# Sliding-window attention softmax: negated scores, min reduction, and the sink held as an extra score column

A Trainium2 kernel in raw Bass, reviewed for correctness before it was run.

## The reference

~~~python
import jax, jax.numpy as jnp
from jax import lax
import numpy as np
D_MODEL = 1024
BATCH = 1
SEQ = 2048
DEPTH = 2
CONV_WIDTH = 512
CONV_K = 3
POOL_WINDOWS = (2, 4, 8, 16)
POOL_WIDTH = 512
POOL_GROUP = POOL_WIDTH // len(POOL_WINDOWS)
EVEN_SIZES = (CONV_WIDTH, CONV_WIDTH, CONV_WIDTH, CONV_WIDTH, POOL_WIDTH, POOL_WIDTH)
EVEN_IN = sum(EVEN_SIZES)
EVEN_OUT = CONV_WIDTH + POOL_WIDTH
ATT_HEADS = 8
ATT_KV_HEADS = 2
ATT_HEAD_DIM = 64
ATT_WIDTH = ATT_HEADS * ATT_HEAD_DIM
ATT_KV_WIDTH = ATT_KV_HEADS * ATT_HEAD_DIM
WINDOW = 128
BLOCK = 128
MLSTM_HEADS = 4
MLSTM_QK_DIM = 64
MLSTM_V_DIM = 128
MLSTM_QK_WIDTH = MLSTM_HEADS * MLSTM_QK_DIM
MLSTM_WIDTH = MLSTM_HEADS * MLSTM_V_DIM
CHUNK = 64
ODD_SIZES = (ATT_WIDTH, ATT_KV_WIDTH, ATT_KV_WIDTH, ATT_WIDTH,
             MLSTM_QK_WIDTH, MLSTM_QK_WIDTH, MLSTM_WIDTH, MLSTM_HEADS, MLSTM_HEADS,
             MLSTM_WIDTH, MLSTM_WIDTH)
ODD_IN = sum(ODD_SIZES)
ODD_OUT = ATT_WIDTH + MLSTM_WIDTH
N_EVEN = (DEPTH + 1) // 2
N_ODD = DEPTH // 2
RMS_EPS = 1e-6
kernel_name = "hybrid_conv_pool_swa_mlstm_trunk"
def rmsnorm(x, g):
    xf = x.astype(jnp.float32)
    y = xf * lax.rsqrt(jnp.mean(xf * xf, axis=-1, keepdims=True) + RMS_EPS)
    return (y * g.astype(jnp.float32)).astype(x.dtype)
def split_cols(p, sizes):
    idx = np.cumsum(sizes)[:-1].tolist()
    return jnp.split(p, idx, axis=-1)
def alibi_slopes(n):
    return jnp.asarray([2.0 ** (-8.0 * (h + 1) / n) for h in range(n)], dtype=jnp.float32)
def short_conv_mixer(xa, bg, cg, conv_w):
    u = cg * xa
    y = lax.conv_general_dilated(
        u, conv_w[:, None, :].astype(u.dtype), window_strides=(1,),
        padding=[(CONV_K - 1, 0)], dimension_numbers=('NWC', 'WIO', 'NWC'),
        feature_group_count=u.shape[-1])
    return bg * y
def pool_mixer(u, pool_w, pool_scale):
    S = u.shape[1]
    t1 = jnp.arange(1, S + 1, dtype=jnp.float32)[None, :, None]
    outs = []
    for ug, w in zip(jnp.split(u, len(POOL_WINDOWS), axis=-1), POOL_WINDOWS):
        uf = ug.astype(jnp.float32)
        cs = jnp.cumsum(uf, axis=1)
        cs_lag = jnp.pad(cs, ((0, 0), (w, 0), (0, 0)))[:, :S]
        outs.append(((cs - cs_lag) / jnp.minimum(t1, float(w)) - uf).astype(u.dtype))
    d = jnp.stack(outs, axis=2)
    y = jnp.einsum('bsgc,gcd->bsgd', d, pool_w).reshape(u.shape)
    return y * pool_scale
def sliding_window_attention(q, k, v, sinks):
    B, S = q.shape[0], q.shape[1]
    NB = S // BLOCK
    R = ATT_HEADS // ATT_KV_HEADS
    qb = q.reshape(B, NB, BLOCK, ATT_KV_HEADS, R, ATT_HEAD_DIM)
    def with_prev(t):
        tb = t.reshape(B, NB, BLOCK, ATT_KV_HEADS, ATT_HEAD_DIM)
        prev = jnp.pad(tb, ((0, 0), (1, 0), (0, 0), (0, 0), (0, 0)))[:, :NB]
        return jnp.concatenate([prev, tb], axis=2)
    kk, vv = with_prev(k), with_prev(v)
    s = jnp.einsum('bnqgrd,bnkgd->bngrqk', qb, kk).astype(jnp.float32) * (ATT_HEAD_DIM ** -0.5)
    qi = jnp.arange(BLOCK)[:, None]
    kj = jnp.arange(2 * BLOCK)[None, :]
    dist = qi + BLOCK - kj
    in_window = (dist >= 0) & (dist < WINDOW)
    key_valid = (jnp.arange(NB)[:, None, None] > 0) | (kj >= BLOCK)[None]
    mask = in_window[None] & key_valid
    slopes = alibi_slopes(ATT_HEADS).reshape(ATT_KV_HEADS, R)
    s = s - slopes[:, :, None, None] * dist.astype(jnp.float32)
    s = jnp.where(mask[None, :, None, None], s, -jnp.inf)
    sink = jnp.broadcast_to(sinks.astype(jnp.float32).reshape(ATT_KV_HEADS, R)[:, :, None, None],
                            s.shape[:-1] + (1,))
    p = jax.nn.softmax(jnp.concatenate([s, sink], axis=-1), axis=-1)[..., :-1]
    o = jnp.einsum('bngrqk,bnkgd->bnqgrd', p.astype(vv.dtype), vv)
    return o.reshape(B, S, ATT_WIDTH)
def mlstm(q, k, v, i_pre, f_pre):
    B, S = q.shape[0], q.shape[1]
    H, L = MLSTM_HEADS, CHUNK
    NC = S // L
    f32 = jnp.float32
    def chunk(t):
        t = t.astype(f32).reshape((B, NC, L) + t.shape[2:])
        return jnp.moveaxis(t, 3, 1)
    qc = chunk(q) * (MLSTM_QK_DIM ** -0.5)
    kc, vc, ic = chunk(k), chunk(v), chunk(i_pre)
    b = jnp.cumsum(jax.nn.log_sigmoid(chunk(f_pre)), axis=-1)
    bL = b[..., -1]
    a = bL[..., None] - b + ic
    m_chunk = jnp.max(a, axis=-1)
    w = jnp.exp(a - m_chunk[..., None])
    Kc = jnp.einsum('bhcl,bhcld,bhcle->bhcde', w, kc, vc)
    Nc = jnp.einsum('bhcl,bhcld->bhcd', w, kc)
    def step(carry, inp):
        C, n, m = carry
        bL_c, m_c, K_c, N_c = inp
        m_new = jnp.maximum(bL_c + m, m_c)
        decay = jnp.exp(bL_c + m - m_new)
        sc = jnp.exp(m_c - m_new)
        C_new = decay[..., None, None] * C + sc[..., None, None] * K_c
        n_new = decay[..., None] * n + sc[..., None] * N_c
        return (C_new, n_new, m_new), (C, n, m)
    init = (jnp.zeros((B, H, MLSTM_QK_DIM, MLSTM_V_DIM), f32),
            jnp.zeros((B, H, MLSTM_QK_DIM), f32),
            jnp.zeros((B, H), f32))
    xs = (jnp.moveaxis(bL, 2, 0), jnp.moveaxis(m_chunk, 2, 0),
          jnp.moveaxis(Kc, 2, 0), jnp.moveaxis(Nc, 2, 0))
    _, (Cp, Np, Mp) = lax.scan(step, init, xs)
    Cp, Np, Mp = jnp.moveaxis(Cp, 0, 2), jnp.moveaxis(Np, 0, 2), jnp.moveaxis(Mp, 0, 2)
    g = b + Mp[..., None]
    Dm = b[..., :, None] - b[..., None, :] + ic[..., None, :]
    Dm = jnp.where(jnp.tril(jnp.ones((L, L), bool)), Dm, -jnp.inf)
    m_t = jnp.maximum(g, jnp.max(Dm, axis=-1))
    inter = jnp.exp(g - m_t)
    qk = jnp.einsum('bhcld,bhcsd->bhcls', qc, kc) * jnp.exp(Dm - m_t[..., None])
    num = inter[..., None] * jnp.einsum('bhcld,bhcde->bhcle', qc, Cp) + jnp.einsum('bhcls,bhcse->bhcle', qk, vc)
    den = inter * jnp.einsum('bhcld,bhcd->bhcl', qc, Np) + jnp.sum(qk, axis=-1)
    h = num / jnp.maximum(jnp.abs(den), jnp.exp(-m_t))[..., None]
    h = jnp.moveaxis(h, 1, 3).reshape(B, S, MLSTM_WIDTH)
    return h
def even_layer(x, norm_g, w_in, conv_w, pool_w, pool_scale, w_out):
    h = rmsnorm(x, norm_g)
    xa, bg, cg, gate_a, u, gate_b = split_cols(h @ w_in, EVEN_SIZES)
    ya = short_conv_mixer(xa, bg, cg, conv_w) * jax.nn.silu(gate_a)
    yb = pool_mixer(u, pool_w, pool_scale) * jax.nn.silu(gate_b)
    return x + jnp.concatenate([ya, yb], axis=-1) @ w_out
def odd_layer(x, norm_g, w_in, i_bias, f_bias, sinks, w_out):
    B, S = x.shape[0], x.shape[1]
    h = rmsnorm(x, norm_g)
    (cq, ck, cv, gate_c, dq, dk, dv, di, df, do, gate_d) = split_cols(h @ w_in, ODD_SIZES)
    att = sliding_window_attention(
        cq.reshape(B, S, ATT_HEADS, ATT_HEAD_DIM),
        ck.reshape(B, S, ATT_KV_HEADS, ATT_HEAD_DIM),
        cv.reshape(B, S, ATT_KV_HEADS, ATT_HEAD_DIM), sinks)
    yc = att * jax.nn.silu(gate_c)
    mem = mlstm(dq.reshape(B, S, MLSTM_HEADS, MLSTM_QK_DIM),
                dk.reshape(B, S, MLSTM_HEADS, MLSTM_QK_DIM),
                dv.reshape(B, S, MLSTM_HEADS, MLSTM_V_DIM),
                di.astype(jnp.float32) + i_bias.astype(jnp.float32),
                df.astype(jnp.float32) + f_bias.astype(jnp.float32))
    yd = (mem * jax.nn.sigmoid(do.astype(jnp.float32))).astype(x.dtype) * jax.nn.silu(gate_d)
    return x + jnp.concatenate([yc, yd], axis=-1) @ w_out
def setup_inputs(seed: int = 0) -> dict:
    key = jax.random.key(seed)
    ks = jax.random.split(key, 16)
    nrm = jax.random.normal
    D = D_MODEL
    return {
        "x": nrm(ks[0], (BATCH, SEQ, D), jnp.float32),
        "even_norm": 1.0 + 0.02 * nrm(ks[1], (N_EVEN, D), jnp.float32),
        "even_w_in": nrm(ks[2], (N_EVEN, D, EVEN_IN), jnp.float32) * D ** -0.5,
        "even_conv_w": nrm(ks[3], (N_EVEN, CONV_K, CONV_WIDTH), jnp.float32) * CONV_K ** -0.5,
        "even_pool_w": nrm(ks[4], (N_EVEN, len(POOL_WINDOWS), POOL_GROUP, POOL_GROUP), jnp.float32) * POOL_GROUP ** -0.5,
        "even_pool_scale": 1.0 + 0.02 * nrm(ks[5], (N_EVEN, POOL_WIDTH), jnp.float32),
        "even_w_out": nrm(ks[6], (N_EVEN, EVEN_OUT, D), jnp.float32) * EVEN_OUT ** -0.5,
        "odd_norm": 1.0 + 0.02 * nrm(ks[7], (N_ODD, D), jnp.float32),
        "odd_w_in": nrm(ks[8], (N_ODD, D, ODD_IN), jnp.float32) * D ** -0.5,
        "odd_i_bias": 0.1 * nrm(ks[9], (N_ODD, MLSTM_HEADS), jnp.float32),
        "odd_f_bias": 3.0 + 0.1 * nrm(ks[10], (N_ODD, MLSTM_HEADS), jnp.float32),
        "odd_sinks": 0.1 * nrm(ks[11], (N_ODD, ATT_HEADS), jnp.float32),
        "odd_w_out": nrm(ks[12], (N_ODD, ODD_OUT, D), jnp.float32) * ODD_OUT ** -0.5,
        "final_norm": 1.0 + 0.02 * nrm(ks[13], (D,), jnp.float32),
    }
def reference(x, even_norm, even_w_in, even_conv_w, even_pool_w, even_pool_scale, even_w_out,
              odd_norm, odd_w_in, odd_i_bias, odd_f_bias, odd_sinks, odd_w_out, final_norm):
    for layer in range(DEPTH):
        j = layer // 2
        if layer % 2 == 0:
            x = even_layer(x, even_norm[j], even_w_in[j], even_conv_w[j], even_pool_w[j],
                           even_pool_scale[j], even_w_out[j])
        else:
            x = odd_layer(x, odd_norm[j], odd_w_in[j], odd_i_bias[j], odd_f_bias[j],
                          odd_sinks[j], odd_w_out[j])
    return rmsnorm(x, final_norm)
_drawn_inputs = setup_inputs
def setup_inputs(seed=0):
    import zlib
    import numpy as np
    out = dict(_drawn_inputs(seed))
    spreads = {}
    factors = {'even_pool_scale': 3.672, 'odd_i_bias': 4.489, 'odd_sinks': 53.5, 'final_norm': 7.532}
    for name, (base, spread) in spreads.items():
        noise = np.random.default_rng([zlib.crc32(name.encode()), seed]).standard_normal(out[name].shape)
        drawn = base * np.exp(spread * noise) if base else spread * noise
        out[name] = __import__('jax').numpy.asarray(drawn.astype(out[name].dtype))
    for name, factor in factors.items():
        out[name] = (out[name] * factor).astype(out[name].dtype)
    return out
~~~

## The kernel before

This version passed the check below.

Parts that the change does not touch are left out, as marked.

~~~python
from contextlib import ExitStack
import concourse.bass as bass
from concourse import mybir
F32 = mybir.dt.float32
F32R = mybir.dt.float32r
ALU = mybir.AluOpType
ACT = mybir.ActivationFunctionType
AX = mybir.AxisListType
P = 128
D = 1024
S = 2048
TB = 512
NB = S // TB
TT = TB // P
KT = D // P
HALF = D // 2
CONV = 512
GROUPS = 4
HEADS, KVH, HD = 8, 2, 64
MH, MD, ME = 4, 64, 128
EPS = 1e-6
MASKED = -1e30
QSCALE = 0.125
E_XA, E_BG, E_CG, E_GA, E_U, E_GB = (CONV * i for i in range(6))
O_CQ, O_CK, O_CV, O_GC, O_DQ, O_DK, O_DV, O_DI, O_DO = 0, 512, 640, 768, 1280, 1536, 1792, 2304, 2312
O_GD = O_DO + 512
U_CONV, U_POOL, U_EOUT = 0, 16, 24
U_DV, U_DK, U_DQ, U_CK, U_CV, U_CQ, U_DOGD, U_GC, U_OOUT = 32, 36, 38, 40, 41, 42, 46, 54, 58
UNITS = 66
HALVES = 2 * UNITS
EXTRA = 12
HALVES_OF = (HALVES,) + 3 * (HALVES + 2 * EXTRA,)
HALVES_TO = tuple(sum(HALVES_OF[:b]) for b in range(NB))
TILES_TO = (0, 15, 18, 21)
SPLIT_OUT = 1
RAW_AT, FIRST_SAVE, SAVE_GROUP, SAVED_AT = 78, 86, 10, 126
STAGES = 5
SLOTS0, SLOTS = 6, 6
OOUT_ORDER = (2, 3, 0, 1)
PIECES = 2 * TT
WARM = 24
POOL_SETUP = 50
CONSTS = 7
IDENT_STEPS = 2
VEC_SETUP = 8 + HEADS
T1, T3, T2, T4 = range(4)
PRODUCTS = P1, P2, P5, P6, P3, P4, P7 = range(7)
SUM1, SUM2, SUM4, SUM3 = range(4)
SUM_TILE = {SUM2: 0, SUM4: 1, SUM1: 2, SUM3: 3}
SUM_PLACE = {SUM3: 0, SUM4: 1, SUM1: 2, SUM2: 3}
ODD_BANK = (2, 0, 2, 0)
Q1, Q2, Q3, Q4, Q5, Q6, Q7 = range(7)
X_AT = 126
SPARE_AT, SPARES, KEY_AT = 2 * U_OOUT + EXTRA, 6, 47
ODD_ORDER = ((),) + 2 * ((Q2, Q4, Q1, Q5, Q6, Q7, Q3),) + ((Q4, Q1, Q6, Q7, Q5, Q2, Q3),)
ODD_SUM1, ODD_SUM2, ODD_SUM3, ODD_SUM4 = range(4)
NEXT_BANK = (0, 4, 0, 4)
LAST_SUMS = (ODD_SUM2, ODD_SUM3, ODD_SUM1, ODD_SUM4)
LAST_PARTS = {Q4: 2, Q1: 4, Q6: 10, Q7: 14, Q5: 18, Q2: 20, Q3: 22}
def trunk(nc, x, even_norm, even_w_in, even_conv_w, even_pool_w, even_pool_scale, even_w_out,
# ... lines 61 to 63 left out
    split_dram = nc.dram_tensor("split_weights", [HALVES, P, 2 * HALF], F32, kind="Internal").ap()
    combined_dram = nc.dram_tensor("combined_weights", [2, 4, 4, P, 2 * HALF], F32, kind="Internal").ap()
    rows_dram = nc.dram_tensor("gate_rows", [MH, 2, TB], F32, kind="Internal").ap()
# ... lines 67 to 144 left out
    with ctx:
        def sb(name, shape, dt=F32):
            return ctx.enter_context(nc.sbuf_tensor(name, shape, dt))
        def sem(name):
            return ctx.enter_context(nc.semaphore(name))
# ... lines 150 to 161 left out
        proj = sb("proj", [P, 8 * TB + MH * TT])
        work = sb("work", [P, 8 * TB])
        x_early = stages[:, 0:4, :].rearrange("p (t s) d -> p t (s d)", t=2)
        sums4 = res[:, :, :].rearrange("p k (s t) -> p k s t", s=4)
        total = [work[:, 2048 + 512 * i:2560 + 512 * i] for i in range(2)]
        q_att = [y_hi, y_lo]
        KW = P + TB
        keys = sb("keys", [P, 2, KVH, KW], F32R)
# ... lines 170 to 178 left out
        k_mem = proj[:, 2 * TB:4 * TB].rearrange("p (j t) -> p j t", j=2)
        v_mem = proj[:, 4 * TB:].rearrange("p (c h e) -> p c h e", c=TT, h=MH)
        PW = TB + 16
        distance, window = proj[:, 0:2 * P], proj[:, 2 * P:4 * P]
        temps = [[t[:, PW * i:PW * (i + 1)] for t in (work, proj)] for i in range(5)]
        conv_u, (conv_y, conv_c, conv_t, conv_g) = temps[0], [[t[:, 0:TB] for t in two] for two in temps[1:]]
        pool_u, pool_t, pool_g, pool_s, pool_d = temps
        pool_diff = [(pool_s, pool_d)[(g + 1) % 2][g % 2] for g in range(GROUPS)]
        xs = [work[:, D * i:D * i + D] for i in range(2)]
        scores = work[:, 0:4 * TB].rearrange("p (i k) -> p i k", i=8)
        p_hi, p_lo = y_hi[:, 6:8, :], y_lo[:, 6:8, :]
        low_rows = [work[0:HD, 4 * TB + TB * i:5 * TB + TB * i] for i in range(2)]
        row_bc = [work[:, 768 * i:768 * i + 512].rearrange("p (h t) -> p h t", h=MH) for i in range(2)]
        inter_bc = [work[:, 768 * i + 512:768 * i + 768].rearrange("p (h t) -> p h t", h=2) for i in range(2)]
        decay_w = work[:, 1536:2048].rearrange("p (h t) -> p h t", h=MH)
        k_wr = work[:, 2048:2304].rearrange("p (h t) -> p h t", h=MH)
        mem_tok = [work[:, 2304 + 512 * i:2816 + 512 * i].rearrange("p (h e) -> p h e", h=MH) for i in range(2)]
        q_plain = sb("q_plain", [P, MH, P])
        km_hi, km_lo = y_hi[:, 4:6, :], y_lo[:, 4:6, :]
        qp_hi, qp_lo = [t[:, 6, :].rearrange("p (h t) -> p h t", h=MH) for t in (y_hi, y_lo)]
        q_inter = sb("q_inter", [P, MH, P])
        k_hist = sb("k_hist", [P, P])
        v_att = sb("v_att", [P, TT + 1, KVH, 2 * HD], F32R)
        state = sb("state", [P, 2, ME + 1])
        bias = sb("bias", [P, HEADS, 2 * P])
        causal = sb("causal", [P, P])
        ident = sb("ident", [P, P])
        ones = sb("ones", [P, TT, MH, 1])
        conv_hist = sb("conv_hist", [P, 4, 2])
# ... lines 208 to 215 left out
        small = sb("small", [P, 8])
        first, power, eps = [small[:, i:i + 1] for i in range(3)]
        carry_m, carry_b = [small[0:MH, i:i + 1] for i in (3, 4)]
        gate_bias = small[0:32 + MH, 5:6]
        neg_sink = sb("neg_sink", [P, HEADS])
        wg_raw = res[:, 1, 0:KT * 2 * MH].rearrange("p (k c) -> p k c", k=KT)
        wg = sb("wg", [P, KT, P], F32R)
        ib, fb = gate_bias[0:MH, :], gate_bias[32:32 + MH, :]
        chunk_mask = mixed[0:MH, 7, :]
        gate_sum = work[0:32 + MH, 2304:2816]
        rows_t = work[0:64 + MH, 3328:3840]
        row_u, row_w, row_den = [rows_t[32 * i:32 * i + MH, :] for i in range(3)]
        row_t = mixed[0:MH, 4, :]
        row_c = mixed[0:MH, 5, :]
        row_m = mixed[0:MH, 6, :]
        cols = sb("cols", [P, 2, 3 * MH])
        den = sb("den", [P, 2, MH])
        sums = sb("sums", [P, 3, TT, 2])
        rs = sb("rs", [P, TT, 3])
        inv_sum = sb("inv_sum", [P, 4, 4])
        sm = sb("sm", [P, 2, 20])
        v_turn = sb("v_turn", [P, TT - 1, KVH, 2 * HD], F32R)
        norm_squares, end_squares = proj[:, 3072:3584], work[:, 3072:3584]
        cv_chan = mixed[:, 2, :]
        diff_hi, diff_lo = [[t[:, 4 + g, :] for g in range(GROUPS)] for t in (y_hi, y_lo)]
        v_diff, v_diff_lo = [mixed[:, i, :].rearrange("p (t g d) -> p t g d", t=TT, g=KVH) for i in range(2)]
        v_step = ((slice(0, 1), v_att[:, 0:1, :, :]), (slice(1, TT), v_turn[:, :, :, :]))
        step_of = (v_att[:, 0],) + tuple(v_turn[:, i] for i in range(TT - 1))
        gate_tanh = [proj[:, i * TB:(i + 1) * TB] for i in range(2)]
        gate_a, gate_b = proj[:, 2 * TB:3 * TB], proj[:, 3 * TB:4 * TB]
# ... lines 246 to 260 left out
        bank = [ctx.enter_context(nc.psum_tensor(f"bank{i}", [P, 512], F32)) for i in range(2)]
        pair_a = ctx.enter_context(nc.psum_tensor("pair_a", [P, 2, 512], F32))
        pair_b = ctx.enter_context(nc.psum_tensor("pair_b", [P, 2, 512], F32))
        pair_c = ctx.enter_context(nc.psum_tensor("pair_c", [P, 2, 512], F32))
        banks = [bank[0][:, :], bank[1][:, :], pair_a[:, 0, :], pair_a[:, 1, :],
                 pair_b[:, 0, :], pair_b[:, 1, :], pair_c[:, 0, :], pair_c[:, 1, :]]
        s_staged = [sem(f"staged{i}") for i in range(STAGES)]
        s_split = sem("split")
# ... lines 269 to 405 left out
        def _(sp):
            def stage_half(i):
                for src, parts, c, width in halves[i]:
                    dst = stage[i % STAGES][parts]
                    if c is not None:
                        dst = dst.rearrange("p (k c) -> p k c", k=4)[:, :, c:c + width]
                    sp.dma_start(dst, src).then_inc(s_staged[i % STAGES], 16)
            def load_half(n):
                sp.dma_start(places[place_of[n]].bitcast(F32), later[n]).then_inc(s_slot[place_of[n]], 16)
# ... lines 415 to 453 left out
            for b in range(1, NB):
                for i in range(HALVES_OF[b]):
# ... lines 456 to 482 left out
                    if i in (KEY_AT, SPARE_AT):
                        sp.wait_ge(s_half, HALVES + n)
                        opening = first_key[2 * (b - 1):2 * b] if i == KEY_AT else first_spare[SPARES * (b - 1):SPARES * b]
                        for first in opening:
                            load_half(first)
                    if n in follower:
                        sp.wait_ge(s_half, HALVES + n + 1)
# ... lines 490 to 493 left out
        def _(pool):
# ... lines 495 to 499 left out
            def sync():
                pool.wait_ge(s_pool, n[0])
            def select(tensor, compare, fill, base, pattern, multiplier):
                sync()
                step(g.affine_select(out=tensor, in_=tensor, compare_op=compare, fill=fill, base=base,
                                     pattern=pattern, channel_multiplier=multiplier))
            step(g.memset(ident[:, :], 0.0))
            select(ident[:, :], ALU.not_equal, 1.0, 0, [[-1, P]], 1)
            assert n[0] == IDENT_STEPS
            step(g.memset(power[:, :], -0.5))
            step(g.memset(eps[:, :], EPS))
            step(g.memset(causal[:, :], 0.0))
            select(causal[:, :], ALU.is_ge, MASKED, 0, [[1, P]], -1)
            step(g.iota(distance, pattern=[[-1, 2 * P]], base=P, channel_multiplier=1,
                        allow_small_or_imprecise_dtypes=True))
            step(g.memset(window, 0.0))
            select(window, ALU.is_ge, MASKED, P, [[-1, 2 * P]], 1)
            select(window, ALU.is_gt, MASKED, 0, [[1, 2 * P]], -1)
            for t in (wg[:, :, :].bitcast(F32), q_plain[:, :, :], q_inter[:, :, :],
                      k_hist[:, :], v_att[:, :, :, :].bitcast(F32), state[:, :, :], conv_hist[:, :, :], pool_hist[:, :, :],
                      carry_m[:, :], carry_b[:, :], work[:, 3328:3840]):
                step(g.memset(t, 0.0))
            step(g.memset(ones[:, :, :, :], 1.0))
            step(g.memset(first[:, :], MASKED))
            def root_of(count, ph, tt, half0, half1):
                o = rs[:, tt, ph:ph + 1]
                pool.wait_ge(s_sq, half0)
                g.tensor_tensor(o, sums[:, ph, tt, 0:1], eps[:, :], ALU.add).then_inc(s_first, 1)
                pool.wait_ge(s_first, count + 1)
                pool.wait_ge(s_sq, half1)
                g.tensor_tensor(o, o, sums[:, ph, tt, 1:2], ALU.add).then_inc(s_square_sum, 1)
                pool.wait_ge(s_square_sum, count + 1)
                g.tensor_tensor(o, o, power[:, :], ALU.pow).then_inc(s_root, 1)
# ... lines 533 to 664 left out
        def _(pe):
# ... lines 666 to 687 left out
            def body(b, opening, closing):
# ... lines 689 to 944 left out
                for tt in range(TT):
                    last = t.transpose(banks[2][:, tt * P:(tt + 1) * P], cv_chan[:, tt * P:(tt + 1) * P], ident[:, :])
                last.then_inc(s_cvt, 1)
                mem_b(1)
# ... lines 949 to 962 left out
                def att_a(p):
                    sbk, g = p // 2, p % 2
                    if p:
                        pe.wait_ge(s_att_added, b * 8 + p)
                    for j in range(4):
                        dst = pair_b[:, j // 2, 256 * (j % 2):256 * (j % 2) + 256]
                        qs, ks = q_att[g][:, j, sbk * P:(sbk + 1) * P], slice(sbk * P, (sbk + 2) * P)
                        t.matmul(dst, qs, k_hh[g][:, ks], start=True, stop=False)
                        last = t.matmul(dst, qs, k_ll[g][:, ks], start=False, stop=True)
                    last.then_inc(s_aa, 1)
                def att_b(p):
                    pe.wait_ge(s_att_scaled, b * 8 + p + 1)
                    if p >= 2:
                        pe.wait_ge(s_p_hi, b * 8 + p - 1)
                        pe.wait_ge(s_p_lo, b * 24 + 3 * (p - 2) + 2)
                    for j in range(4):
                        last = t.transpose(pair_c[:, p % 2, j * P:(j + 1) * P],
                                           scores[:, 4 * (p % 2) + j, 0:P], ident[:, :])
                    last.then_inc(s_ab, 1)
                def att_c(p):
                    sbk, g = p // 2, p % 2
                    pe.wait_ge(s_p_hi, b * 8 + p + 1)
                    pe.wait_ge(s_p_lo, b * 24 + 3 * p + 3)
                    if p == 0:
                        pe.wait_ge(s_v_step, b * 2 + 2)
                        pe.wait_ge(s_mem_out, b * 4 + 4)
                    elif p == 1:
# ... lines 990 to 1111 left out
        def _(act):
# ... lines 1113 to 1127 left out
            for tt in range(TT):
                act.sem_inc(s_store[tt], 1)
            def square(number, ph, src, tt, hf, row=None, opening=False):
                if number is not None:
                    act.wait_ge(s_sq, number)
                a.activation(norm_squares if opening or ph == 1 else end_squares, src[:, tt if row is None else row, hf * HALF:(hf + 1) * HALF], ACT.Square,
                             scale=float(D) ** -0.5, accum_out=sums[:, ph, tt, hf:hf + 1]).then_inc(s_sq, 1)
            def evacuate(count, tt, base=0, first_bank=None):
                bk = base + 2 * (tt % 2) if first_bank is None else first_bank
# ... lines 1137 to 1150 left out
            for dst, src in consts:
                act.dma_start(dst, src, allow_slow_non_contiguous=True).then_inc(s_const, 16)
            act.wait_ge(s_pool, POOL_SETUP)
            def body(b, closing):
                sq = b * 24 + 8
                for c in range(4):
# ... lines 1157 to 1160 left out
                    wait_unit(act, b, U_CONV + 4 * c + 3)
                    a.activation(conv_t[c % 2], banks[4 * (c % 2) + 3], ACT.Tanh, scale=0.5).then_inc(s_conv_t, 1)
                for g in range(GROUPS):
                    wait_unit(act, b, U_POOL + 2 * g)
# ... lines 1165 to 1167 left out
                    a.activation(pool_t[g % 2][:, 0:TB], banks[2 * (g % 2) + 1], ACT.Tanh,
                                 scale=0.5).then_inc(s_pool_t, 1)
                    act.wait_ge(s_pool_diff, b * 4 + g + 1)
                    a.activation(diff_hi[g], pool_diff[g][:, 16:PW], ACT.Copy).then_inc(s_diff_hi, 1)
# ... lines 1172 to 1214 left out
                act.wait_ge(s_gate_sum, b + 1)
                a.activation(row_t[:, :], gate_sum[32:32 + MH, :], ACT.Abs, bias=fb).then_inc(s_row_abs, 1)
                act.wait_ge(s_row_abs, b + 1)
                a.activation(row_t[:, :], row_t[:, :], ACT.Exp, scale=-1.0).then_inc(s_row_exp, 1)
                act.wait_ge(s_row_exp, b + 1)
                a.activation(row_t[:, :], row_t[:, :], ACT.Ln, bias=1.0).then_inc(s_row_ln, 1)
                for i in range(2):
                    wait_unit(act, b, U_DK + i)
                    a.activation(k_mem[:, i, :], banks[i], ACT.Copy).then_inc(s_k_mem, 1)
                    a.activation(km_hi[:, i, :], banks[i], ACT.Copy).then_inc(s_km_hi, 1)
                def key_hi(src, ks):
                    for g in range(KVH):
                        for half in range(2):
# ... lines 1228 to 1232 left out
                act.wait_ge(s_rows_end, b + 1)
                a.activation(gate_rows[:, 0, :], gate_rows[:, 0, :], ACT.Exp).then_inc(s_rows_exp, 1)
                a.activation(row_w, gate_rows[:, 2, :], ACT.Exp).then_inc(s_rows_exp, 1)
                a.activation(row_den, gate_rows[:, 1, :], ACT.Exp).then_inc(s_rows_exp, 1)
                act.wait_ge(s_rows_exp, b * 3 + 1)
                act.dma_start(rows_dram[:, 0, :], gate_rows[:, 0, :]).then_inc(s_rowst, 16)
# ... lines 1239 to 1247 left out
                def memory_query(i):
                    wait_unit(act, b, U_DQ + i)
                    a.activation(q_mem[:, i, :], banks[i], ACT.Copy, scale=QSCALE).then_inc(s_q_mem, 1)
                memory_query(0)
                act.wait_ge(s_rowst, b * 32 + 32)
# ... lines 1253 to 1266 left out
                def mem_exp(c):
# ... lines 1268 to 1270 left out
                    for h in range(MH):
                        last = a.activation(decay_w[:, h, :], row_bc[c % 2][:, h, :], ACT.Exp,
                                            bias=cols[:, c % 2, h:h + 1])
                    last.then_inc(s_mem_exp, 1)
                    if c < TT - 1:
                        mem_q(c + 1)
                def mem_out(c):
                    act.wait_ge(s_mtr, b * 4 + c + 1)
                    a.activation(mixed[:, 4:8, c * P:(c + 1) * P], banks[2].rearrange("p (h t) -> p h t", h=MH),
                                 ACT.Copy).then_inc(s_mem_out, 1)
                def att_query(j):
                    wait_unit(act, b, U_CQ + j)
                    for g in range(KVH):
                        r = slice(64 * g, 64 * g + 64)
                        last = a.activation(q_att[g][r, j, :], banks[j % 2][r], ACT.Copy, scale=QSCALE)
                    last.then_inc(s_q_att, 1)
                wait_unit(act, b, U_CK)
                key_hi(banks[0], slice(P, KW))
                act.wait_ge(s_kh_lo, b + 1)
                a.activation(k_hist[:, :], banks[0][:, TB - P:TB], ACT.Copy).then_inc(s_k_hi, 1)
                mem_exp(0)
                wait_unit(act, b, U_CV)
                act.wait_ge(s_rows_exp, b * 3 + 3)
                a.activation(cv_chan, banks[1], ACT.Copy).then_inc(s_cv_chan, 1)
# ... lines 1295 to 1298 left out
                act.wait_ge(s_hist, b + 1)
                a.activation(v_att[:, 1:TT + 1, :, 0:HD], banks[2].rearrange("p (t g d) -> p t g d", t=TT, g=KVH),
                             ACT.Copy).then_inc(s_v_att, 1)
                mem_exp(2)
# ... lines 1303 to 1305 left out
                mem_exp(3)
                att_query(2)
                mem_out(1)
                att_query(3)
                mem_out(2)
                def att_exp(p):
                    q = p % 2
                    act.wait_ge(s_att_max, b * 8 + p + 1)
                    for j in range(4):
                        a.activation(scores[:, 4 * q + j, 0:P], scores[:, 4 * q + j, 0:P], ACT.Exp,
                                     bias=sm[:, q, 4 + j:5 + j], accum_out=sm[:, q, 8 + j:9 + j])
                    a.activation(sm[:, q, 12:16], sm[:, q, 16:20], ACT.Exp).then_inc(s_att_exp, 1)
                for s in range(12):
                    if s == 1:
                        mem_out(3)
                    if 3 <= s < PIECES + 3:
                        p = s - 3
                        act.wait_ge(s_ac, b * 8 + p + 1)
                        if p >= 2:
                            act.wait_ge(s_att_out, b * 8 + p - 1)
                        a.activation(low_rows[p % 2], banks[2 + p % 2][HD:P], ACT.Copy).then_inc(s_att_low, 1)
                    if 2 <= s < PIECES + 2:
                        act.wait_ge(s_ab, b * 8 + s - 1)
                        a.activation(p_hi[:, 0, :], pair_c[:, s % 2, :], ACT.Copy).then_inc(s_p_hi, 1)
                    if s < PIECES:
                        att_exp(s)
                        act.wait_ge(s_att_sum, b * 8 + s + 1)
                        for j in range(4):
                            sc = scores[:, 4 * (s % 2) + j, 0:P]
                            last = a.activation(sc, sc, ACT.Copy, scale=inv_sum[:, s % 4, j:j + 1])
                        last.then_inc(s_att_scaled, 1)
                    wait_unit(act, b, U_DOGD + s)
                    if s >= 2:
                        act.wait_ge(s_gated, b * 8 + (s // 2 if s < 9 else s - 5))
                    a.activation(gate_tanh[s % 2], banks[s % 2], ACT.Tanh, scale=0.5).then_inc(s_gate_t, 1)
                if b < SPLIT_OUT:
                    plain_end(b, sq)
                elif closing:
# ... lines 1344 to 1406 left out
            def seven_end(b, sq):
                m = b - SPLIT_OUT
                count = [sq]
                def next_square(ph, src, tt, hf, row=None):
                    square(count[0], ph, src, tt, hf, row)
                    count[0] += 1
# ... lines 1413 to 1459 left out
        def _(dve):
            v = nc.vector
            def scale(count, ph, src, tt, row=None):
                if tt >= 2:
                    dve.wait_ge(s_xt, 2 * (count - 2) + 2)
                v.scalar_tensor_tensor(xs[tt % 2], src[:, tt if row is None else row, :], rs[:, tt, ph:ph + 1], gain[:, :],
                                       ALU.mult, ALU.mult).then_inc(s_xs, 1)
            def split_h(count, tt, base=0, first_bank=None):
# ... lines 1468 to 1473 left out
            def even_norm_tiles(first_tile, roots, gain_loads, base=0):
                dve.wait_ge(s_gain, gain_loads)
                for tt in range(TT):
                    dve.wait_ge(s_root, roots + tt + 1)
                    scale(first_tile + tt, 0, xin, tt)
                    if tt:
                        split_h(first_tile + tt - 1, tt - 1, base)
                split_h(first_tile + TT - 1, TT - 1, base)
            even_norm_tiles(0, 0, 16, 4)
            dve.wait_ge(s_const, 16 * CONSTS)
            dve.wait_ge(s_pool, POOL_SETUP)
            v.tensor_scalar(pool_sc[:, :], pool_sc[:, :], 0.5, None, ALU.mult).then_inc(s_vset, 1)
            v.tensor_scalar(neg_sink[:, :], neg_sink[:, :], -1.0, None, ALU.mult).then_inc(s_vset, 1)
            for h in range(HEADS):
                v.scalar_tensor_tensor(bias[:, h, :], distance, -2.0 ** (-8.0 * (h + 1) / HEADS), window,
                                       ALU.mult, ALU.add).then_inc(s_vset, 1)
            for i in range(2):
                c, raw = slice(32 * i, 32 * i + MH), wg_raw[:, :, MH * i:MH * i + MH]
                v.tensor_copy(wg[:, :, c], raw).then_inc(s_vset, 1)
            v.tensor_copy(pool_w_hi[:, :, :], pool_w).then_inc(s_vset, 1)
            dve.wait_ge(s_vset, 5 + HEADS)
            v.tensor_tensor(pool_w_lo[:, :, :], pool_w, pool_w_hi[:, :, :].bitcast(F32), ALU.subtract).then_inc(s_vset, 1)
            for i in range(2):
                c, raw = slice(32 * i, 32 * i + MH), wg_raw[:, :, MH * i:MH * i + MH]
# ... lines 1498 to 1501 left out
            def body(b, closing):
# ... lines 1503 to 1505 left out
                def sync():
                    dve.wait_ge(s_dve, count[0])
                def link(ins):
                    step(ins)
                    sync()
                def split_y(k, full, signal):
                    ts = slice(0, full.shape[-1])
                    link(v.tensor_copy(y_hi[:, k, ts], full))
                    v.tensor_tensor(y_lo[:, k, ts], full, y_hi[:, k, ts].bitcast(F32), ALU.subtract).then_inc(signal, 1)
                for c in range(4):
# ... lines 1516 to 1522 left out
                    wait_unit(dve, b, U_CONV + 4 * c + 1)
                    link(v.tensor_tensor(u[:, 2:2 + TB], conv_c[q], banks[bk + 1], ALU.mult))
                    step(v.tensor_copy(conv_hist[:, c, :], u[:, TB:TB + 2]))
                    link(v.tensor_scalar(y, u[:, 0:TB], conv_w[:, 0, c:c + 1], None, ALU.mult))
                    for k in (1, 2):
                        link(v.scalar_tensor_tensor(y, u[:, k:k + TB], conv_w[:, k, c:c + 1], y, ALU.mult, ALU.add))
                    wait_unit(dve, b, U_CONV + 4 * c + 2)
                    step(v.tensor_tensor(y, y, banks[bk + 2], ALU.mult))
                    dve.wait_ge(s_conv_t, b * 4 + c + 1)
                    link(v.scalar_tensor_tensor(conv_g[q], conv_t[q], 1.0, banks[bk + 3], ALU.add, ALU.mult))
                    link(v.scalar_tensor_tensor(y, y, 0.5, conv_g[q], ALU.mult, ALU.mult))
                    split_y(c, y if opening_block(b) else y[:, 0:2 * P], s_ye)
# ... lines 1535 to 1699 left out
                v.tensor_tensor(by_chunk(gate_rows[:, 0, :]), by_chunk(gate_rows[:, 3, :]),
                                m_prev[:, :].unsqueeze(2).broadcast_to([MH, TT, P]), ALU.add).then_inc(s_rows_end, 1)
                def plain_lo(c):
                    dve.wait_ge(s_qp_hi, b * 4 + c + 1)
                    v.tensor_tensor(qp_lo, q_plain[:, :, :], qp_hi.bitcast(F32), ALU.subtract).then_inc(s_qp_lo, 1)
                def mem_pre(c):
# ... lines 1706 to 1717 left out
                    step(v.tensor_tensor(k_wr, banks[5][:, 0:256].rearrange("p (h d) -> p h d", h=MH),
                                         cols[:, q, MH:2 * MH].unsqueeze(2).broadcast_to([P, MH, MD]), ALU.mult))
                    dve.wait_ge(s_mem_exp, b * 4 + c + 1)
                    v.tensor_tensor(decay_w, banks[4].rearrange("p (h t) -> p h t", h=MH), decay_w,
# ... lines 1722 to 1724 left out
                def mem_post(c):
# ... lines 1726 to 1732 left out
                    sync()
                    link(v.scalar_tensor_tensor(den[:, 1, :], den[:, 0, :], -1.0, den[:, 0, :], ALU.mult, ALU.max))
                    link(v.tensor_tensor(den[:, 1, :], den[:, 1, :], cols[:, q, 2 * MH:3 * MH], ALU.max))
                    link(v.reciprocal(den[:, 1, :], den[:, 1, :]))
                    if c >= 2:
                        dve.wait_ge(s_mtr, b * 4 + c - 1)
                    for i in range(2):
                        last = v.tensor_tensor(mem_tok[q][:, 2 * i:2 * i + 2, :],
                                               pair_c[:, i, 0:2 * ME + 2].rearrange("p (h e) -> p h e", h=2)[:, :, 0:ME],
                                               den[:, 1, 2 * i:2 * i + 2].unsqueeze(2).broadcast_to([P, 2, ME]), ALU.mult)
                    last.then_inc(s_mem_normed, 1)
                def key_lo(src, ks):
                    for g in range(KVH):
                        r = slice(64 * g, 64 * g + 64)
                        for half in range(2):
                            last = v.tensor_tensor(k_ll[g][64 * half:64 * half + 64, ks], src[r],
                                                   k_hh[g][r, ks].bitcast(F32), ALU.subtract)
                    return last
                def query_lo(j):
                    dve.wait_ge(s_q_att, b * 4 + j + 1)
                    for g in range(KVH):
                        r, other = slice(64 * g, 64 * g + 64), slice(64 - 64 * g, 128 - 64 * g)
                        last = v.scalar_tensor_tensor(q_att[g][other, j, :], banks[j % 2][r], QSCALE,
                                                      q_att[g][r, j, :].bitcast(F32), ALU.mult, ALU.subtract)
                    last.then_inc(s_q_lo, 1)
                for i in range(2):
                    dve.wait_ge(s_km_hi, b * 2 + i + 1)
                    dve.wait_ge(s_k_mem, b * 2 + i + 1)
                    v.tensor_tensor(km_lo[:, i, :], k_mem[:, i, :], km_hi[:, i, :].bitcast(F32),
                                    ALU.subtract).then_inc(s_km_lo, 1)
                plain_lo(0)
                def value_steps():
# ... lines 1765 to 1767 left out
                    dve.wait_ge(s_rows_exp, b * 3 + 3)
                    hi, low = slice(0, HD), slice(HD, 2 * HD)
                    old, new = v_att[:, 0:TT, :, :].bitcast(F32), v_att[:, 1:TT + 1, :, :].bitcast(F32)
                    step(v.tensor_tensor(v_diff, old[:, :, :, hi], new[:, :, :, hi], ALU.subtract))
                    link(v.tensor_tensor(v_diff_lo, old[:, :, :, low], new[:, :, :, low], ALU.subtract))
                    link(v.tensor_tensor(v_diff, v_diff, v_diff_lo, ALU.add))
                    for tiles, home in v_step:
                        step(v.tensor_copy(home[:, :, :, hi], v_diff[:, tiles]))
# ... lines 1776 to 1785 left out
                for c in range(1, TT):
                    mem_pre(c)
                    query_lo(c - 1)
                    if c == 1:
                        dve.wait_ge(s_v_att, b + 1)
                        v.tensor_tensor(v_att[:, 1:TT + 1, :, HD:2 * HD],
                                        banks[2].rearrange("p (t g d) -> p t g d", t=TT, g=KVH),
                                        v_att[:, 1:TT + 1, :, 0:HD].bitcast(F32), ALU.subtract).then_inc(s_v_lo, 1)
                    if c == TT - 1:
                        query_lo(c)
                    mem_post(c)
                    if c == 2:
                        value_steps()
                def att_add(p):
                    sbk, g, q = p // 2, p % 2, p % 2
                    dve.wait_ge(s_aa, b * 8 + p + 1)
                    if p >= 2:
                        dve.wait_ge(s_ab, b * 8 + p - 1)
                    sc, src = scores[:, 4 * q:4 * q + 4, :], pair_b[:, :, :].rearrange("p b (j k) -> p (b j) k", j=2)
                    bi = bias[:, 4 * g:4 * g + 4, :]
                    if sbk == 0:
                        v.scalar_tensor_tensor(sc[:, :, 0:P], src[:, :, 0:P], first[:, :], bi[:, :, 0:P], ALU.add, ALU.add)
                        v.tensor_tensor(sc[:, :, P:2 * P], src[:, :, P:2 * P], bi[:, :, P:2 * P],
                                        ALU.add).then_inc(s_att_added, 1)
                    else:
                        v.tensor_tensor(sc, src, bi, ALU.add).then_inc(s_att_added, 1)
                    dve.wait_ge(s_att_added, b * 8 + p + 1)
                    link(v.tensor_tensor(sc[:, :, 0:P], sc[:, :, 0:P], sc[:, :, P:2 * P], ALU.max))
                    link(v.tensor_reduce(sm[:, q, 0:4], sc[:, :, 0:P], AX.X, ALU.max))
                    link(v.scalar_tensor_tensor(sm[:, q, 4:8], sm[:, q, 0:4], -1.0, neg_sink[:, 4 * g:4 * g + 4],
                                                ALU.mult, ALU.min))
                    v.tensor_tensor(sm[:, q, 16:20], sm[:, q, 4:8], neg_sink[:, 4 * g:4 * g + 4],
                                    ALU.subtract).then_inc(s_att_max, 1)
                def att_sum(p):
                    dve.wait_ge(s_att_exp, b * 8 + p + 1)
                    r = inv_sum[:, p % 4, :]
                    link(v.tensor_tensor(r, sm[:, p % 2, 8:12], sm[:, p % 2, 12:16], ALU.add))
                    v.reciprocal(r, r).then_inc(s_att_sum, 1)
                def split_p(p):
                    src = pair_c[:, p % 2, :]
                    by_head = lambda t: t.rearrange("p (j t) -> p j t", j=4)
                    mask = causal[:, :].unsqueeze(1).broadcast_to([P, 4, P])
                    dve.wait_ge(s_p_hi, b * 8 + p + 1)
                    v.tensor_tensor(p_lo[:, 0, :], src, p_hi[:, 0, :].bitcast(F32), ALU.subtract).then_inc(s_p_lo, 1)
                    v.scalar_tensor_tensor(by_head(p_hi[:, 1, :]), mask, 0.0, by_head(src), ALU.is_lt, ALU.mult).then_inc(s_p_lo, 1)
                    dve.wait_ge(s_p_lo, b * 24 + 3 * p + 1)
                    v.scalar_tensor_tensor(by_head(p_lo[:, 1, :]), mask, 0.0, by_head(p_lo[:, 0, :].bitcast(F32)),
                                           ALU.is_lt, ALU.mult).then_inc(s_p_lo, 1)
                def att_combine(p):
                    sbk, g = p // 2, p % 2
                    dve.wait_ge(s_att_low, b * 8 + p + 1)
                    v.tensor_tensor(mixed[64 * g:64 * g + 64, 0:4, sbk * P:(sbk + 1) * P],
                                    banks[2 + p % 2][0:HD].rearrange("p (j t) -> p j t", j=4),
                                    low_rows[p % 2].rearrange("p (j t) -> p j t", j=4), ALU.add).then_inc(s_att_out, 1)
                def gate(u):
                    if u < 8 and u % 2 == 1:
# ... lines 1842 to 1847 left out
                    if 2 <= u <= 8 and u % 2 == 0:
# ... lines 1849 to 1851 left out
                        full = gate_a if j < 2 and b < SPLIT_OUT else mixed[:, 4 + j, :]
                        link(v.scalar_tensor_tensor(full, gate_a, 0.25, gate_b, ALU.mult, ALU.mult))
                        if j < 2:
                            split_y(4 + j, full, s_yo)
# ... lines 1856 to 2038 left out
_INS = ['x', 'even_norm', 'even_w_in', 'even_conv_w', 'even_pool_w', 'even_pool_scale', 'even_w_out',
        'odd_norm', 'odd_w_in', 'odd_i_bias', 'odd_f_bias', 'odd_sinks', 'odd_w_out', 'final_norm']
def kernel(**inputs):
# ... lines 2042 to 2046 left out
    for name in _INS:
        a = np.ascontiguousarray(inputs[name])
        arrays[f"in_{name}"] = a
        args.append(nc.dram_tensor(f"in_{name}", a.shape, mybir.dt.from_np(a.dtype), kind="ExternalInput").ap())
    args.append(nc.dram_tensor("result", (1, S, D), F32, kind="ExternalOutput").ap())
# ... lines 2052 to 2055 left out
~~~

## The change

The change shortens the per-piece softmax chain on the vector and scalar engines. Queries are scaled by -0.125 and the ALiBi and window terms change sign, so the row minimum of the negated scores is directly the bias of `Exp` with `scale=-1.0`. The negated sink sits in a 257th column of each score row. One reduce, one `Exp` per head and its `accum_out` then cover the sink, and the separate sink subtraction, sink `Exp` and sum go away.

~~~diff
--- before.py
+++ after.py
@@ -19,9 +19,10 @@
 HEADS, KVH, HD = 8, 2, 64
 MH, MD, ME = 4, 64, 128
 EPS = 1e-6
 MASKED = -1e30
-QSCALE = 0.125
+QSCALE, ATT_SCALE = 0.125, -0.125
+ROW = 2 * P + 1
 E_XA, E_BG, E_CG, E_GA, E_U, E_GB = (CONV * i for i in range(6))
 O_CQ, O_CK, O_CV, O_GC, O_DQ, O_DK, O_DV, O_DI, O_DO = 0, 512, 640, 768, 1280, 1536, 1792, 2304, 2312
 O_GD = O_DO + 512
 U_CONV, U_POOL, U_EOUT = 0, 16, 24
@@ -184,11 +185,11 @@
         conv_u, (conv_y, conv_c, conv_t, conv_g) = temps[0], [[t[:, 0:TB] for t in two] for two in temps[1:]]
         pool_u, pool_t, pool_g, pool_s, pool_d = temps
         pool_diff = [(pool_s, pool_d)[(g + 1) % 2][g % 2] for g in range(GROUPS)]
         xs = [work[:, D * i:D * i + D] for i in range(2)]
-        scores = work[:, 0:4 * TB].rearrange("p (i k) -> p i k", i=8)
+        scores = work[:, 0:8 * ROW].rearrange("p (i k) -> p i k", i=8)
         p_hi, p_lo = y_hi[:, 6:8, :], y_lo[:, 6:8, :]
-        low_rows = [work[0:HD, 4 * TB + TB * i:5 * TB + TB * i] for i in range(2)]
+        low_rows = [work[0:HD, 8 * ROW + TB * i:8 * ROW + TB * (i + 1)] for i in range(2)]
         row_bc = [work[:, 768 * i:768 * i + 512].rearrange("p (h t) -> p h t", h=MH) for i in range(2)]
         inter_bc = [work[:, 768 * i + 512:768 * i + 768].rearrange("p (h t) -> p h t", h=2) for i in range(2)]
         decay_w = work[:, 1536:2048].rearrange("p (h t) -> p h t", h=MH)
         k_wr = work[:, 2048:2304].rearrange("p (h t) -> p h t", h=MH)
@@ -232,9 +233,9 @@
         den = sb("den", [P, 2, MH])
         sums = sb("sums", [P, 3, TT, 2])
         rs = sb("rs", [P, TT, 3])
         inv_sum = sb("inv_sum", [P, 4, 4])
-        sm = sb("sm", [P, 2, 20])
+        sm = sb("sm", [P, 2, 8])
         v_turn = sb("v_turn", [P, TT - 1, KVH, 2 * HD], F32R)
         norm_squares, end_squares = proj[:, 3072:3584], work[:, 3072:3584]
         cv_chan = mixed[:, 2, :]
         diff_hi, diff_lo = [[t[:, 4 + g, :] for g in range(GROUPS)] for t in (y_hi, y_lo)]
@@ -512,16 +513,16 @@
             select(causal[:, :], ALU.is_ge, MASKED, 0, [[1, P]], -1)
             step(g.iota(distance, pattern=[[-1, 2 * P]], base=P, channel_multiplier=1,
                         allow_small_or_imprecise_dtypes=True))
             step(g.memset(window, 0.0))
-            select(window, ALU.is_ge, MASKED, P, [[-1, 2 * P]], 1)
-            select(window, ALU.is_gt, MASKED, 0, [[1, 2 * P]], -1)
+            select(window, ALU.is_ge, -MASKED, P, [[-1, 2 * P]], 1)
+            select(window, ALU.is_gt, -MASKED, 0, [[1, 2 * P]], -1)
             for t in (wg[:, :, :].bitcast(F32), q_plain[:, :, :], q_inter[:, :, :],
                       k_hist[:, :], v_att[:, :, :, :].bitcast(F32), state[:, :, :], conv_hist[:, :, :], pool_hist[:, :, :],
                       carry_m[:, :], carry_b[:, :], work[:, 3328:3840]):
                 step(g.memset(t, 0.0))
             step(g.memset(ones[:, :, :, :], 1.0))
-            step(g.memset(first[:, :], MASKED))
+            step(g.memset(first[:, :], -MASKED))
             def root_of(count, ph, tt, half0, half1):
                 o = rs[:, tt, ph:ph + 1]
                 pool.wait_ge(s_sq, half0)
                 g.tensor_tensor(o, sums[:, ph, tt, 0:1], eps[:, :], ALU.add).then_inc(s_first, 1)
@@ -976,9 +977,9 @@
                         pe.wait_ge(s_p_hi, b * 8 + p - 1)
                         pe.wait_ge(s_p_lo, b * 24 + 3 * (p - 2) + 2)
                     for j in range(4):
                         last = t.transpose(pair_c[:, p % 2, j * P:(j + 1) * P],
-                                           scores[:, 4 * (p % 2) + j, 0:P], ident[:, :])
+                                           scores[:, 4 * (p % 2) + j, P:2 * P], ident[:, :])
                     last.then_inc(s_ab, 1)
                 def att_c(p):
                     sbk, g = p // 2, p % 2
                     pe.wait_ge(s_p_hi, b * 8 + p + 1)
@@ -1281,9 +1282,9 @@
                 def att_query(j):
                     wait_unit(act, b, U_CQ + j)
                     for g in range(KVH):
                         r = slice(64 * g, 64 * g + 64)
-                        last = a.activation(q_att[g][r, j, :], banks[j % 2][r], ACT.Copy, scale=QSCALE)
+                        last = a.activation(q_att[g][r, j, :], banks[j % 2][r], ACT.Copy, scale=ATT_SCALE)
                     last.then_inc(s_q_att, 1)
                 wait_unit(act, b, U_CK)
                 key_hi(banks[0], slice(P, KW))
                 act.wait_ge(s_kh_lo, b + 1)
@@ -1311,11 +1312,11 @@
                 def att_exp(p):
                     q = p % 2
                     act.wait_ge(s_att_max, b * 8 + p + 1)
                     for j in range(4):
-                        a.activation(scores[:, 4 * q + j, 0:P], scores[:, 4 * q + j, 0:P], ACT.Exp,
-                                     bias=sm[:, q, 4 + j:5 + j], accum_out=sm[:, q, 8 + j:9 + j])
-                    a.activation(sm[:, q, 12:16], sm[:, q, 16:20], ACT.Exp).then_inc(s_att_exp, 1)
+                        sc = scores[:, 4 * q + j, P:ROW]
+                        last = a.activation(sc, sc, ACT.Exp, bias=sm[:, q, j:j + 1], scale=-1.0, accum_out=sm[:, q, 4 + j:5 + j])
+                    last.then_inc(s_att_exp, 1)
                 for s in range(12):
                     if s == 1:
                         mem_out(3)
                     if 3 <= s < PIECES + 3:
@@ -1330,9 +1331,9 @@
                     if s < PIECES:
                         att_exp(s)
                         act.wait_ge(s_att_sum, b * 8 + s + 1)
                         for j in range(4):
-                            sc = scores[:, 4 * (s % 2) + j, 0:P]
+                            sc = scores[:, 4 * (s % 2) + j, P:2 * P]
                             last = a.activation(sc, sc, ACT.Copy, scale=inv_sum[:, s % 4, j:j + 1])
                         last.then_inc(s_att_scaled, 1)
                     wait_unit(act, b, U_DOGD + s)
                     if s >= 2:
@@ -1484,9 +1485,9 @@
             dve.wait_ge(s_pool, POOL_SETUP)
             v.tensor_scalar(pool_sc[:, :], pool_sc[:, :], 0.5, None, ALU.mult).then_inc(s_vset, 1)
             v.tensor_scalar(neg_sink[:, :], neg_sink[:, :], -1.0, None, ALU.mult).then_inc(s_vset, 1)
             for h in range(HEADS):
-                v.scalar_tensor_tensor(bias[:, h, :], distance, -2.0 ** (-8.0 * (h + 1) / HEADS), window,
+                v.scalar_tensor_tensor(bias[:, h, :], distance, 2.0 ** (-8.0 * (h + 1) / HEADS), window,
                                        ALU.mult, ALU.add).then_inc(s_vset, 1)
             for i in range(2):
                 c, raw = slice(32 * i, 32 * i + MH), wg_raw[:, :, MH * i:MH * i + MH]
                 v.tensor_copy(wg[:, :, c], raw).then_inc(s_vset, 1)
@@ -1751,9 +1752,9 @@
                 def query_lo(j):
                     dve.wait_ge(s_q_att, b * 4 + j + 1)
                     for g in range(KVH):
                         r, other = slice(64 * g, 64 * g + 64), slice(64 - 64 * g, 128 - 64 * g)
-                        last = v.scalar_tensor_tensor(q_att[g][other, j, :], banks[j % 2][r], QSCALE,
+                        last = v.scalar_tensor_tensor(q_att[g][other, j, :], banks[j % 2][r], ATT_SCALE,
                                                       q_att[g][r, j, :].bitcast(F32), ALU.mult, ALU.subtract)
                     last.then_inc(s_q_lo, 1)
                 for i in range(2):
                     dve.wait_ge(s_km_hi, b * 2 + i + 1)
@@ -1800,28 +1801,24 @@
                     sbk, g, q = p // 2, p % 2, p % 2
                     dve.wait_ge(s_aa, b * 8 + p + 1)
                     if p >= 2:
                         dve.wait_ge(s_ab, b * 8 + p - 1)
-                    sc, src = scores[:, 4 * q:4 * q + 4, :], pair_b[:, :, :].rearrange("p b (j k) -> p (b j) k", j=2)
+                    sc, src = scores[:, 4 * q:4 * q + 4, 0:ROW], pair_b[:, :, :].rearrange("p b (j k) -> p (b j) k", j=2)
                     bi = bias[:, 4 * g:4 * g + 4, :]
                     if sbk == 0:
+                        step(v.tensor_copy(sc[:, :, 2 * P:ROW], neg_sink[:, 4 * g:4 * g + 4].unsqueeze(2)))
                         v.scalar_tensor_tensor(sc[:, :, 0:P], src[:, :, 0:P], first[:, :], bi[:, :, 0:P], ALU.add, ALU.add)
                         v.tensor_tensor(sc[:, :, P:2 * P], src[:, :, P:2 * P], bi[:, :, P:2 * P],
                                         ALU.add).then_inc(s_att_added, 1)
                     else:
-                        v.tensor_tensor(sc, src, bi, ALU.add).then_inc(s_att_added, 1)
+                        v.tensor_tensor(sc[:, :, 0:2 * P], src, bi, ALU.add).then_inc(s_att_added, 1)
                     dve.wait_ge(s_att_added, b * 8 + p + 1)
-                    link(v.tensor_tensor(sc[:, :, 0:P], sc[:, :, 0:P], sc[:, :, P:2 * P], ALU.max))
-                    link(v.tensor_reduce(sm[:, q, 0:4], sc[:, :, 0:P], AX.X, ALU.max))
-                    link(v.scalar_tensor_tensor(sm[:, q, 4:8], sm[:, q, 0:4], -1.0, neg_sink[:, 4 * g:4 * g + 4],
-                                                ALU.mult, ALU.min))
-                    v.tensor_tensor(sm[:, q, 16:20], sm[:, q, 4:8], neg_sink[:, 4 * g:4 * g + 4],
-                                    ALU.subtract).then_inc(s_att_max, 1)
+                    link(v.tensor_tensor(sc[:, :, P:2 * P], sc[:, :, 0:P], sc[:, :, P:2 * P], ALU.min))
+                    v.tensor_reduce(sm[:, q, 0:4], sc[:, :, P:ROW], AX.X, ALU.min).then_inc(s_att_max, 1)
                 def att_sum(p):
                     dve.wait_ge(s_att_exp, b * 8 + p + 1)
                     r = inv_sum[:, p % 4, :]
-                    link(v.tensor_tensor(r, sm[:, p % 2, 8:12], sm[:, p % 2, 12:16], ALU.add))
-                    v.reciprocal(r, r).then_inc(s_att_sum, 1)
+                    v.reciprocal(r, sm[:, p % 2, 4:8]).then_inc(s_att_sum, 1)
                 def split_p(p):
                     src = pair_c[:, p % 2, :]
                     by_head = lambda t: t.rearrange("p (j t) -> p j t", j=4)
                     mask = causal[:, :].unsqueeze(1).broadcast_to([P, 4, P])
~~~

## The check

The check is the build for the chip, then a run in the instruction-level simulator with its race detector on. The run must end, and the outputs must be finite and agree with the reference within bounds. The ways it can end:

A. it passes
B. a data race: two accesses to the same memory (SBUF, PSUM or DRAM) that nothing orders, a PSUM bank conflict among them
C. a semaphore race: a wait that different increments can meet, or an increment or clear that is not ordered with a wait and can change what the wait sees
D. deadlock or hang: instructions wait on each other for ever, whether the build finds the cycle, the simulator stops, or the run times out
E. NaN or inf turns up in an output or on the way
F. wrong values: finite, but they differ from the reference by more than the check allows
G. a read of memory that was never written or still holds another tile's data, or an access out of bounds
H. the build refuses the kernel: no space, an operand or instruction that the hardware rules do not allow, or a check of the builder such as low-precision accumulation
I. the chip stops the program with an error

## The review, before the run

**Sink column over the trips (least trusted).** `att_add(p)` runs for p = 0..7 in each block, with `sbk, g, q = p // 2, p % 2, p % 2`. The sink enters only under `if sbk == 0:`, through `step(v.tensor_copy(sc[:, :, 2 * P:ROW], neg_sink[...]))`, so only at p = 0 and 1. The else branch writes `sc[:, :, 0:2 * P]` and leaves column 256 alone. Since q equals g, keeping the column across pieces would be sound if nobody else wrote it.

`att_exp` does write it. `sc = scores[:, 4 * q + j, P:ROW]` is both input and output of `a.activation(sc, sc, ACT.Exp, ...)`. After p = 0 the column holds exp(m - neg_sink), a number in (0, 1]. At p = 2 `v.tensor_reduce(sm[:, q, 0:4], sc[:, :, P:ROW], AX.X, ALU.min)` takes that number as a negated sink, and `Exp` adds it to the sum. Each later trip feeds on the one before.

With numbers:
- Sink +5, largest score 2: m = -5 and the column becomes exp(-5 + 5) = 1. The next piece sees a sink of -1, so the denominator gains about 0.37 instead of about 148.
- Sink -5, largest score 2: m = -2 and the column becomes exp(-2 - 5), about 0.0009. The next piece sees a sink near 0, which adds 1 instead of 0.007.

The inputs scale `odd_sinks` by 53.5, a spread of about 5, so the sink strongly shapes many heads. Six of the eight pieces per block are wrong, which is three quarters of the tokens. All values stay finite and the denominator stays positive.

**Order around the column.** The accesses are ordered, so this is not a race. The copy's `step` is covered by the `link` on the min before the reduce. ACT waits `s_att_max`. The next overwrite of scores waits `s_ab`, which follows `s_att_scaled`.

**Signs.** -q·k/8 + slope·distance + 1e30 outside the window is the negated score. Both query halves use `ATT_SCALE`. Masks and `first` are positive, and 2e30 fits fp32. For each k exactly one of columns k and k + 128 is in the window, so the fold by `ALU.min` is right. The Trainium skill's "ScalarE: Activation LUTs" gives func(scale·in + bias), so the first piece computes exp(score - max) correctly.

**`work` layout.** `scores` covers 0..2055, `low_rows` 2056..3079.
- Row 7 reaches eight columns into `k_wr` (2048..2303). PE reads that for the last chunk; the p = 1 write waits for `s_aa` from `att_a(1)`, which appears to come later in PE order. Part of that code is left out.
- `low_rows[1]` enters `end_squares` by eight columns (3072..3079). Final squares follow the output projection, which needs `att_combine`. An early next-x square would be the risk, but ACT first passes the `s_gated` waits.
- `total[0]` now overlaps the tail of row 7. Its uses are not shown; it already overlapped `low_rows`, which lives as late.

**`sm` and `inv_sum`.** `sm` has 8 columns: minima 0:4, sums 4:8. DVE's overwrite of the minima at p + 2 follows `s_ab`. ACT's overwrite of the sums follows its own `s_att_sum` wait.

**Counts.** `s_att_max`, `s_att_exp` and `s_att_sum` still rise once per piece. `POOL_SETUP` and `s_vset` keep their totals. `s_dve` follows `count[0]`; its start line is hidden but reads as a running count.

**Shapes and build.** 2056 / 8 = 257, the copy is [128, 4, 1] on both sides, and odd fp32 offsets remain 4-byte aligned. PE reads `P:2 * P`, which excludes the sink. No uninitialised column is read.

A 0.02, B 0.04, C 0.005, D 0.01, E 0.01, F 0.90, G 0.005, H 0.01, I 0.00.

Forecast: F.

## The result

The version gave wrong values.

~~~text
output 0 (1, 2048, 1024): relative error 2.283e-02 (under 2e-2 is asked for); farthest at (0, 328, 60): 12.078505516052246 for 13.998753547668457
~~~

## Why

The fault is a value written once per block and kept for later trips in memory that another engine overwrites on every trip.

`att_add(p)` puts the negated sink into column 256 of each score row only under `if sbk == 0:`, with `step(v.tensor_copy(sc[:, :, 2 * P:ROW], neg_sink[:, 4 * g:4 * g + 4].unsqueeze(2)))`. With `sbk, g, q = p // 2, p % 2, p % 2` that is p = 0 and p = 1 of each block. For p = 2 to 7 the else branch writes `sc[:, :, 0:2 * P]` and relies on what the column already holds.

`att_exp` sets `sc = scores[:, 4 * q + j, P:ROW]` and calls `a.activation(sc, sc, ACT.Exp, ...)`. The output covers column 256, so after p = 0 the column holds exp(m - c), where c is the negated sink and m the row minimum. At p = 2, which has the same q, `v.tensor_reduce(sm[:, q, 0:4], sc[:, :, P:ROW], AX.X, ALU.min)` reads that number as the negated sink. The `Exp` then adds it to the sum through `accum_out`.

The arithmetic, for a largest score of 2 in every piece:
- Sink +5: m = -5 and the column becomes exp(0) = 1. Piece 2 adds exp(-1), about 0.37, to the unnormalised denominator, where exp(5), about 148, belongs.
- In that same row the column then goes to exp(-2 - 1) = 0.05, exp(-2.05) = 0.13, and settles near 0.12. The real sink is forgotten, and the row behaves as if the sink were close to 0.
- Sink -5: the column becomes exp(-7), about 0.0009. The next piece adds about 1 where 0.007 belongs.

The leftover stays finite, the denominator stays finite and positive, and the accesses are ordered. The outcome is therefore wrong values, not a race or a NaN. The farthest element fits: token 328 lies in block 0 with 328 // 128 = 2, so its pieces are p = 4 and 5. One position alone proves little.

The small size of the error, 2.283e-02 against 2e-2, is plausible. Attention fills half the rows of the output projection, and its result is added to a residual that starts from an `x` drawn with unit spread. That is an estimate, not a measurement.

No repair is shown. A small one is to move the `tensor_copy` of `neg_sink` out of `if sbk == 0:` so that it runs for every p (not run). It would cure the cause, because each reduce would then see the real sink. Its ordering should already hold. For p >= 2 the DVE first passes `dve.wait_ge(s_ab, b * 8 + p - 1)`. That follows PE's wait on `s_att_scaled`, which ACT raises after the `Exp` of piece p - 2.

Extra `step` calls should be harmless. The change cut the `s_dve` steps in these two functions from 32 to 10 per block without touching the start of the count, which is in the lines left out, and the run still ended. So `count[0]` appears to run on rather than restart from a fixed number.

The sign changes, the positive masks, `ATT_SCALE`, the smaller `sm` and the transpose from `P:2 * P` check out by reading and do not cause this. The evidence does not settle whether the shifted `scores` and `low_rows` overlaps in `work` add any error, since some users of that memory are left out. No run isolates the sink column.

## On a chip

The chip would give wrong attention too, because the overwrite is plain data flow in the code: ACT's `Exp` writes column 256 and the next piece's reduce reads it, with semaphores ordering the two. It should end with finite, wrong output and nothing in the code to report it. This rests on the code; no chip run is shown.

## The review in hindsight

The review named the cause and the right letter. The deciding step was to ask who else writes the column that the else branch leaves alone, and to answer from the slice: it "is both input and output of `a.activation(sc, sc, ACT.Exp, ...)`". Following p = 0 into p = 2 with numbers then showed that the leftover was a plausible sink rather than a harmless one. Closing the ordering separately ("this is not a race") kept the forecast off B.

One gap is real. The review gave F 0.90 without estimating how far the error in the attention shrinks through the gate, the output projection and the residual. The run missed the bound only narrowly, 2.283e-02 against 2e-2, so certainty about the fault was not quite certainty about the check.

## What to carry to other kernels

When a constant is stored beside working data and set only on the first trip, list every later instruction whose output slice covers it. An in-place operation widened to read the constant also overwrites it. Follow the buffer to its second use with a number in hand, because a leftover such as exp(...) is finite, ordered and plausible, and here only the comparison with the reference caught it. Estimate too how much of the error reaches the output: here a sink lost in six of eight pieces per block exceeded the bound only narrowly.
